# A change to a kernel

A Trainium2 kernel in Tile for eight cores. Each change is traced through the code before it is run; then its result is given, and at the end why.

## The inputs

From the reference program:

~~~python
D_MODEL = 1024
BATCH = 1
SEQ = 256
DEPTH = 2
N_A_LAYERS = DEPTH // 2
N_B_LAYERS = DEPTH - N_A_LAYERS
GDN_HEADS = 8
GDN_HEAD_DIM = D_MODEL // GDN_HEADS
GDN_WIDTH = GDN_HEADS * GDN_HEAD_DIM
CONV_K = 4
GDN_CHUNK = 64
A_IN_COLS = 4 * GDN_WIDTH + 2 * GDN_HEADS
MOBA_HEADS = 8
MOBA_HEAD_DIM = D_MODEL // MOBA_HEADS
MOBA_WIDTH = MOBA_HEADS * MOBA_HEAD_DIM
MOBA_BLOCK = 256
MOBA_TOP_K = 3
MOBA_Q_CHUNK = 32
DEEPNORM_ALPHA = (2 * DEPTH) ** 0.25
DEEPNORM_BETA = (8 * DEPTH) ** -0.25
LN_EPS = 1e-5
RMS_EPS = 1e-6
kernel_name = "yoco_gated_deltanet_moba_deepnorm"
_drawn_inputs = setup_float32
def setup_float32(seed: int = 0) -> dict:
    key = jax.random.key(0)
    ks = jax.random.split(key, 16)
    nrm = jax.random.normal
    f32 = jnp.float32
    x = nrm(ks[0], (BATCH, SEQ, D_MODEL), f32)
    a_w_in = nrm(ks[1], (N_A_LAYERS, D_MODEL, A_IN_COLS), f32) * D_MODEL ** -0.5
    a_conv_w = nrm(ks[2], (N_A_LAYERS, CONV_K, 3 * GDN_WIDTH), f32) * CONV_K ** -0.5
    a_A_log = jnp.log(jax.random.uniform(ks[3], (N_A_LAYERS, GDN_HEADS), f32, 1.0, 16.0))
    dt = jnp.exp(jax.random.uniform(ks[4], (N_A_LAYERS, GDN_HEADS), f32,
                                    math.log(1e-3), math.log(1e-1)))
    a_dt_bias = jnp.log(jnp.expm1(dt))
    a_norm_w = 1.0 + 0.02 * nrm(ks[5], (N_A_LAYERS, GDN_HEAD_DIM), f32)
    a_w_out = nrm(ks[6], (N_A_LAYERS, GDN_WIDTH, D_MODEL), f32) * GDN_WIDTH ** -0.5 * DEEPNORM_BETA
    a_ln_g = 1.0 + 0.02 * nrm(ks[7], (N_A_LAYERS, D_MODEL), f32)
    a_ln_b = 0.02 * nrm(ks[8], (N_A_LAYERS, D_MODEL), f32)
    b_w_kv = nrm(ks[9], (D_MODEL, 2 * MOBA_WIDTH), f32) * D_MODEL ** -0.5
    b_w_in = nrm(ks[10], (N_B_LAYERS, D_MODEL, 2 * MOBA_WIDTH), f32) * D_MODEL ** -0.5
    b_w_out = nrm(ks[11], (N_B_LAYERS, MOBA_WIDTH, D_MODEL), f32) * MOBA_WIDTH ** -0.5 * DEEPNORM_BETA
    b_ln_g = 1.0 + 0.02 * nrm(ks[12], (N_B_LAYERS, D_MODEL), f32)
    b_ln_b = 0.02 * nrm(ks[13], (N_B_LAYERS, D_MODEL), f32)
    return {"x": x, "a_w_in": a_w_in, "a_conv_w": a_conv_w, "a_A_log": a_A_log,
            "a_dt_bias": a_dt_bias, "a_norm_w": a_norm_w, "a_w_out": a_w_out,
            "a_ln_g": a_ln_g, "a_ln_b": a_ln_b, "b_w_kv": b_w_kv, "b_w_in": b_w_in,
            "b_w_out": b_w_out, "b_ln_g": b_ln_g, "b_ln_b": b_ln_b}
def setup_float32(seed=0):
    import zlib
    import numpy as np
    out = dict(_drawn_inputs(seed))
    spreads = {}
    factors = {'a_norm_w': 8.0, 'a_ln_g': 2.864, 'a_ln_b': 2.924, 'b_ln_g': 2.884, 'b_ln_b': 2.747}
    for name, (base, spread) in spreads.items():
        noise = np.random.default_rng([zlib.crc32(name.encode()), seed]).standard_normal(out[name].shape)
        drawn = base * np.exp(spread * noise) if base else spread * noise
        out[name] = __import__('jax').numpy.asarray(drawn.astype(out[name].dtype))
    for name, factor in factors.items():
        out[name] = (out[name] * factor).astype(out[name].dtype)
    return out
def setup_inputs():
    return {k: jnp.asarray(v).astype(jnp.bfloat16) for k, v in setup_float32(0).items()}
~~~

## The kernel

This version passes the check below.

~~~python
import numpy as np
import ml_dtypes
from concourse import mybir
import concourse.bass as bass
BF = mybir.dt.bfloat16
F32 = mybir.dt.float32
ACT = mybir.ActivationFunctionType
OP = mybir.AluOpType
AX = mybir.AxisListType
ET = mybir.EngineType
GROUPS = [list(range(8))]
ALPHA = float((2 * 2) ** 0.25)
SC = float(128 ** -0.5)
def input_shard_spec():
    return {}
def _consts():
    i = np.arange(128)
    I, J = i[:, None], i[None, :]
    low = I > J
    m2 = -1.0 * (low & (I // 2 == J // 2))
    m8 = -1.0 * (low & (I // 8 == J // 8) & (I // 2 != J // 2))
    m32 = -1.0 * (low & (I // 32 == J // 32) & (I // 8 != J // 8))
    m128 = -1.0 * (low & (I // 32 != J // 32))
    up = 1.0 * (J >= I)
    cneg = -1e30 * (J > I)
    b16 = np.concatenate([m2, m8, m32, m128, up, cneg], axis=1).astype(ml_dtypes.bfloat16)
    blk = ((1.0 / 1024) * (I % 32 == J % 32)).astype(np.float32)
    return b16, blk
def kernel(tc, ins, outs):
    nc = tc.nc
    out = outs[0]
    b16_np, blk_np = _consts()
    cb_d = nc.inline_tensor(b16_np, name="cb16")
    blk_d = nc.inline_tensor(blk_np, name="cblk")
    from contextlib import ExitStack
    with ExitStack() as st:
        sb = st.enter_context(tc.sbuf_pool(name="sb", bufs=1))
        ps = st.enter_context(tc.psum_pool(name="ps", bufs=1))
        st.enter_context(tc.manual_schedule(engines={ET.PE, ET.Activation, ET.DVE, ET.Pool, ET.SP}))
        def T(shape, dt, name):
            return sb.tile(shape, dt, name=name)
        def B(k, shape, name, dt=F32):
            return ps.tile(shape, dt, name=name, tag=f"b{k}", bufs=1)
        V, S, G, P, Y = nc.vector, nc.scalar, nc.gpsimd, nc.tensor, nc.sync
        x_sb = T([128, 4, 2, 256], BF, "x_sb")
        xv = ins["x"][0].rearrange("(a p) (q c) -> p q a c", p=128, c=256)
        Y.dma_start(out=x_sb[:, 0], in_=xv[:, 0])
        S.dma_start(out=x_sb[:, 1], in_=xv[:, 1])
        Y.dma_start(out=x_sb[:, 2], in_=xv[:, 2])
        S.dma_start(out=x_sb[:, 3], in_=xv[:, 3])
        dum = T([128, 512], BF, "dum")
        V.memset(dum[:], 0.0)
        pid = Y.partition_id()
        pidv = V.partition_id()
        WA = T([128, 4, 8, 128], BF, "WA")
        wav = ins["a_w_in"][0].rearrange("(a p) c -> p a c", p=128)
        a_off = [1024, 2048, 0, 3072]
        wab = T([128, 8, 16], BF, "wab")
        S.dma_start(out=wab[:], in_=ins["a_w_in"][0, :, 4096:4112].rearrange("(a p) c -> p a c", p=128))
        al = T([128, 2, 8], BF, "al")
        Y.dma_start(out=WA[:, 0, 0:4], in_=wav[:, 0:4, bass.ds(pid * 128 + a_off[0], 128)])
        cwr = T([4, 3, 128], BF, "cwr")
        cwv = ins["a_conv_w"][0].rearrange("j (s r) -> j s r", s=3)
        Y.dma_start(out=cwr[:], in_=cwv[:, :, bass.ds(pid * 128, 128)])
        Y.dma_start(out=WA[:, 0, 4:8], in_=wav[:, 4:8, bass.ds(pid * 128 + a_off[0], 128)])
        cb = T([128, 6, 128], BF, "cb")
        Y.dma_start(out=cb[:], in_=cb_d[:, :].rearrange("p (a c) -> p a c", c=128))
        M2, M8, M32, M128, UP, CNEG = (cb[:, k, :] for k in range(6))
        for s in (1, 2, 3):
            Y.dma_start(out=WA[:, s], in_=wav[:, :, bass.ds(pid * 128 + a_off[s], 128)])
        BLKt = T([128, 128], F32, "BLKt")
        Y.dma_start(out=BLKt[:], in_=blk_d[:, :])
        BLK = BLKt[:]
        nwr = T([1, 128], BF, "nwr")
        Y.dma_start(out=nwr[:], in_=ins["a_norm_w"][0:1, :])
        xres = T([128, 256], BF, "xres")
        Y.dma_start(out=xres[:], in_=ins["x"][0, bass.ds(pid * 32, 32), :].rearrange("t (j f) -> j t f", f=256))
        rows = T([128, 4, 256], BF, "rows")
        def load_rows(r, nm):
            Y.dma_start(out=rows[:, r, :], in_=ins[nm][0:1, :].rearrange("o (j f) -> j o f", f=256).to_broadcast([4, 32, 256]))
        WO1 = T([128, 8, 1024], BF, "WO1")
        wo1v = ins["a_w_out"][0].rearrange("(a p) c -> p a c", p=128)
        for a in range(4):
            Y.dma_start(out=WO1[:, 2 * a:2 * a + 2], in_=wo1v[:, 2 * a:2 * a + 2])
        WB = T([128, 4, 8, 128], BF, "WB")
        kvv = ins["b_w_kv"].rearrange("(a p) c -> p a c", p=128)
        qzv = ins["b_w_in"][0].rearrange("(a p) c -> p a c", p=128)
        Y.dma_start(out=WB[:, 0], in_=kvv[:, :, bass.ds(pid * 128, 128)])
        Y.dma_start(out=WB[:, 1], in_=qzv[:, :, bass.ds(pid * 128, 128)])
        Y.dma_start(out=WB[:, 2], in_=qzv[:, :, bass.ds(pid * 128 + 1024, 128)])
        Y.dma_start(out=WB[:, 3], in_=kvv[:, :, bass.ds(pid * 128 + 1024, 128)])
        load_rows(0, "a_ln_g")
        load_rows(1, "a_ln_b")
        WO2 = T([128, 8, 1024], BF, "WO2")
        wo2v = ins["b_w_out"][0].rearrange("(a p) c -> p a c", p=128)
        IDN = T([128, 128], BF, "IDN")
        G.memset(IDN[:], 0.0)
        G.affine_select(out=IDN[:], in_=IDN[:], compare_op=OP.not_equal, fill=1.0, base=0, pattern=[[-1, 128]], channel_multiplier=1)
        G.dma_start(out=al[:, 0, :], in_=ins["a_A_log"][0:1, :].partition_broadcast(128))
        G.dma_start(out=al[:, 1, :], in_=ins["a_dt_bias"][0:1, :].partition_broadcast(128))
        TRI = T([128, 128], F32, "TRI")
        G.memset(TRI[:], 1.0)
        G.affine_select(out=TRI[:], in_=TRI[:], compare_op=OP.is_ge, fill=0.0, base=0, pattern=[[1, 128]], channel_multiplier=-1)
        cst = T([128, 8], F32, "cst")
        V.memset(cst[:, 0:1], float(np.e))
        V.memset(cst[:, 1:2], 4e-6)
        V.memset(cst[:, 2:3], 0.0)
        V.memset(cst[:, 4:6], -0.5)
        V.memset(cst[:, 6:8], 0.5)
        ep = T([1, 2], F32, "ep")
        V.memset(ep[:, 0:1], 0.0)
        V.memset(ep[:, 1:2], 1e-5 / (ALPHA * ALPHA))
        onef = T([128, 128], F32, "onef")
        V.memset(onef[:], 1.0)
        ones = T([128, 1], BF, "ones")
        V.memset(ones[:], 1.0)
        onesq = T([128, 128], BF, "onesq")
        V.memset(onesq[:], 1.0)
        pre = T([128, 3, 260], BF, "pre")
        V.memset(pre[:, :, 0:4], 0.0)
        scr = T([128, 1], F32, "scr")
        S.activation(scr[:], cst[:, 2:3], ACT.Softplus)
        nw = [0]
        def warm(n, bk, cols=512):
            nw[0] += 1
            w = B(bk, [128, 512], f"wm{nw[0]}")
            for _ in range(n):
                P.matmul(w[:, 0:cols], dum[:, 0:128], dum[:, 0:cols], start=True, stop=True)
        def mm(o, *pairs):
            for n, (a, b) in enumerate(pairs):
                P.matmul(o, a[:], b[:], start=(n == 0), stop=(n == len(pairs) - 1))
        warm(4, 7)
        warm(1, 7, 128)
        xT = T([128, 8, 256], BF, "xT")
        for q in range(4):
            if q < 3:
                pt = B(q, [128, 2, 256], f"pt{q}", BF)
                pts = [pt[:, 0, :], pt[:, 1, :]]
            else:
                pts = [B(3 + c, [128, 256], f"pt3{c}", BF)[:] for c in range(2)]
            for c in range(2):
                for t in range(2):
                    P.transpose(pts[c][:, 128 * t:128 * t + 128], x_sb[:, q, t, 128 * c:128 * c + 128], IDN[:])
            if q < 3:
                V.tensor_copy(xT[:, 2 * q:2 * q + 2, :], pt[:])
            else:
                V.tensor_copy(xT[:, 6, :], pts[0])
                S.copy(xT[:, 7, :], pts[1])
        pg = B(0, [128, 2, 16], "pg")
        for t in range(2):
            for k in range(8):
                P.matmul(pg[:, t, :], xT[:, k, 128 * t:128 * t + 128], wab[:, k, :], start=(k == 0), stop=(k == 7))
        pcw = B(1, [128, 3, 4], "pcw", BF)
        ppk = B(2, [128, 256], "ppk")
        for k in range(4):
            P.matmul(ppk[:], WA[:, 0, k, :], xT[:, k, :], start=(k == 0), stop=False)
        for s in range(3):
            P.transpose(pcw[:, s, :], cwr[:, s, :], IDN[0:4, 0:4])
        for k in range(4, 8):
            P.matmul(ppk[:], WA[:, 0, k, :], xT[:, k, :], start=False, stop=(k == 7))
        alf = T([128, 2], F32, "alf")
        V.tensor_copy(alf[:], al[:, :, bass.ds(pidv, 1)].rearrange("p a o -> p (a o)"))
        ea = T([128, 1], F32, "ea")
        G.tensor_tensor(ea[:], cst[:, 0:1], alf[:, 0:1], OP.pow)
        ga = T([128, 2], F32, "ga")
        V.tensor_scalar(ga[:], pg[:, :, bass.ds(pidv + 8, 1)].rearrange("p a o -> p (a o)"), alf[:, 1:2], None, OP.add)
        gb = T([128, 2], F32, "gb")
        V.tensor_copy(gb[:], pg[:, :, bass.ds(pidv, 1)].rearrange("p a o -> p (a o)"))
        sp = T([128, 2], F32, "sp")
        S.activation(sp[:], ga[:], ACT.Softplus)
        tb = T([128, 2], F32, "tb")
        S.activation(tb[:], gb[:], ACT.Tanh, scale=0.5)
        gg = T([128, 2], F32, "gg")
        V.tensor_scalar(gg[:], sp[:], ea[:], -1.0, OP.mult, OP.mult)
        cw = T([128, 12], F32, "cw")
        cwb = T([128, 12], BF, "cwb")
        V.tensor_copy(cwb[:], pcw[:].rearrange("p s j -> p (s j)"))
        V.tensor_copy(cw[:], pcw[:].rearrange("p s j -> p (s j)"))
        diag = T([128, 3, 4, 128], BF, "diag")
        def mkdiag(s, j0, j1):
            G.tensor_tensor(diag[:, s, j0:j1, :], IDN[:].unsqueeze(1).to_broadcast([128, j1 - j0, 128]),
                            cwb[:, 4 * s + j0:4 * s + j1].unsqueeze(2).to_broadcast([128, j1 - j0, 128]), OP.mult)
        mkdiag(1, 2, 4)
        for j in range(2):
            V.tensor_scalar(diag[:, 1, j, :], IDN[:], cw[:, 4 + j:5 + j], None, OP.mult)
        mkdiag(2, 0, 4)
        mkdiag(0, 0, 4)
        V.tensor_copy(pre[:, 0, 4:260], ppk[:])
        gbc = [gg[:, t:t + 1].to_broadcast([128, 128]) for t in range(2)]
        pgr = [B(7, [128, 128], "pgr0"), B(3, [128, 128], "pgr1")]
        pgc = B(6, [128, 2], "pgc")
        P.matmul(pgc[:, 0:1], TRI[:], gg[:, 0:1], start=True, stop=True)
        P.matmul(pgc[:, 1:2], onef[:], gg[:, 0:1], start=True, stop=False)
        P.matmul(pgc[:, 1:2], TRI[:], gg[:, 1:2], start=False, stop=True)
        P.matmul(pgr[0][:], gbc[0], TRI[:], start=True, stop=True)
        pck = B(2, [128, 256], "pck")
        for j in range(4):
            P.matmul(pck[:], diag[:, 1, j, :], pre[:, 0, 1 + j:257 + j], start=(j == 0), stop=(j == 3))
        P.matmul(pgr[1][:], gbc[0], onef[:], start=True, stop=False)
        P.matmul(pgr[1][:], gbc[1], TRI[:], start=False, stop=True)
        gcc = T([128, 2], F32, "gcc")
        ngc = T([128, 2], F32, "ngc")
        V.tensor_scalar_mul(ngc[:], pgc[:], -1.0)
        V.tensor_copy(gcc[:], pgc[:])
        beta = T([128, 2], F32, "beta")
        V.tensor_scalar(beta[:], tb[:], 0.5, 0.5, OP.mult, OP.add)
        dl = T([128, 2, 128], F32, "dl")
        E = T([128, 2, 128], BF, "E")
        BD10 = T([128, 128], BF, "BD10")
        DT = T([128, 3, 128], BF, "DT")
        thk = T([128, 256], F32, "thk")
        S.activation(dl[:, 0, :], pgr[0][:], ACT.Abs, bias=ngc[:, 0:1])
        S.activation(E[:, 0, :], dl[:, 0, :], ACT.Exp, scale=-1.0)
        S.activation(thk[:], pck[:], ACT.Tanh, scale=0.5)
        S.activation(dl[:, 1, :], pgr[1][:], ACT.Abs, bias=ngc[:, 1:2])
        S.activation(E[:, 1, :], dl[:, 1, :], ACT.Exp, scale=-1.0)
        S.activation(BD10[:], pgr[0][:], ACT.Exp, scale=-1.0, bias=gcc[:, 1:2])
        S.activation(DT[:, 2, :], pgr[1][:], ACT.Exp, bias=ngc[:, 0:1])
        sT = T([128, 2, 256], BF, "sT")
        kT, qT = sT[:, 0, :], sT[:, 1, :]
        EM = T([128, 2, 2, 128], BF, "EM")
        Eb = T([128, 2, 128], BF, "Eb")
        k2 = T([128, 256], BF, "k2")
        V.scalar_tensor_tensor(EM[:, 0, 0, :], E[:, 0, :], beta[:, 0:1], M2, OP.mult, OP.mult)
        V.scalar_tensor_tensor(EM[:, 1, 0, :], E[:, 0, :], beta[:, 0:1], M8, OP.mult, OP.mult)
        V.scalar_tensor_tensor(kT, thk[:], 1.0, pck[:], OP.add, OP.mult)
        V.tensor_tensor(k2[:], kT, kT, OP.mult)
        pss = B(5, [128, 2], "pss")
        pG = [B(4, [128, 2, 128], "pG0"), B(6, [128, 128], "pG1")]
        P.matmul(pss[:, 0:2], onef[0:1, :], cst[0:1, 1:2].to_broadcast([1, 2]), start=True, stop=False)
        ppv = B(0, [128, 256], "ppv")
        for k in range(8):
            P.matmul(ppv[:], WA[:, 1, k, :], xT[:, k, :], start=(k == 0), stop=(k == 7))
        kt = [kT[:, 0:128], kT[:, 128:256]]
        mm(pG[0][:, 0, :], (kt[0], kt[0]))
        for t in range(2):
            P.matmul(pss[:, t:t + 1], k2[:, 128 * t:128 * t + 128], ones[:], start=False, stop=(t == 1))
        mm(pG[1][:], (kt[1], kt[1]))
        mm(pG[0][:, 1, :], (kt[1], kt[0]))
        ppq = B(1, [128, 256], "ppq")
        for k in range(8):
            P.matmul(ppq[:], WA[:, 2, k, :], xT[:, k, :], start=(k == 0), stop=(k == 7))
        rc = T([128, 2], F32, "rc")
        for n, m in enumerate([M2, M8]):
            V.scalar_tensor_tensor(EM[:, n, 1, :], E[:, 1, :], beta[:, 1:2], m, OP.mult, OP.mult)
        V.reciprocal(rc[:], pss[:])
        C2 = [T([128, 128], BF, f"C2_{t}") for t in range(2)]
        C2t = [T([128, 128], BF, f"C2t_{t}") for t in range(2)]
        C8 = [T([128, 128], BF, f"C8_{t}") for t in range(2)]
        Ak = T([128, 2, 128], BF, "Ak")
        for t in range(2):
            G.tensor_scalar(Eb[:, t, :], E[:, t, :], beta[:, t:t + 1], None, OP.mult)
        S.activation(Ak[:, 1, :], pG[1][:], ACT.Copy, scale=rc[:, 1:2])
        V.scalar_tensor_tensor(C2[0][:], pG[0][:, 0, :], rc[:, 0:1], EM[:, 0, 0, :], OP.mult, OP.mult)
        V.transpose(C2t[0][:], C2[0][:])
        V.scalar_tensor_tensor(C8[0][:], pG[0][:, 0, :], rc[:, 0:1], EM[:, 1, 0, :], OP.mult, OP.mult)
        V.tensor_tensor(C2[1][:], Ak[:, 1, :], EM[:, 0, 1, :], OP.mult)
        V.transpose(C2t[1][:], C2[1][:])
        V.tensor_tensor(C8[1][:], Ak[:, 1, :], EM[:, 1, 1, :], OP.mult)
        S.copy(pre[:, 1, 4:260], ppv[:])
        X, Xt = [0, 0], [0, 0]
        for t in range(2):
            X[t], Xt[t] = T([128, 128], BF, f"X2_{t}"), T([128, 128], BF, f"X2t_{t}")
        for t in range(1):
            G.tensor_tensor(X[t][:], C2[t][:], IDN[:], OP.add)
            G.tensor_tensor(Xt[t][:], C2t[t][:], IDN[:], OP.add)
        Cm = T([128, 2, 2, 128], BF, "Cm")
        C10 = T([128, 128], BF, "C10")
        nb1 = T([128, 1], F32, "nb1")
        H = {}
        def f_ak():
            S.activation(Ak[:, 0, :], pG[0][:, 0, :], ACT.Copy, scale=rc[:, 0:1])
            G.tensor_tensor(Ak[:], Ak[:], Eb[:], OP.mult)
            G.tensor_tensor(Cm[:, 0], Ak[:], M32.unsqueeze(1).to_broadcast([128, 2, 128]), OP.mult)
            G.tensor_tensor(rk[:], rc[:], cst[:, 6:8], OP.pow)
            G.tensor_tensor(bvk[:], rk[:], beta[:], OP.mult)
            G.tensor_tensor(Cm[:, 1], Ak[:], M128.unsqueeze(1).to_broadcast([128, 2, 128]), OP.mult)
            G.tensor_tensor(DT[:, 0:2, :], E[:], UP.unsqueeze(1).to_broadcast([128, 2, 128]), OP.mult)
        rk = T([128, 2], F32, "rk")
        bvk = T([128, 2], F32, "bvk")
        def f_vconv():
            H["pcv"] = B(0, [128, 2, 128], "pcv")
            for t in range(2):
                for j in range(4):
                    P.matmul(H["pcv"][:, t, :], pre[:, 1, 1 + j + 128 * t:129 + j + 128 * t], diag[:, 2, j, :], start=(j == 0), stop=(j == 3))
            H["thv"] = T([128, 2, 128], F32, "thv")
            S.activation(H["thv"][:], H["pcv"][:], ACT.Tanh, scale=0.5)
        bv = T([128, 2, 128], BF, "bv")
        def f_v2():
            vs = T([128, 2, 128], F32, "vs")
            V.scalar_tensor_tensor(vs[:], H["thv"][:], 1.0, H["pcv"][:], OP.add, OP.mult)
            for t in range(2):
                G.tensor_scalar(bv[:, t, :], vs[:, t, :], bvk[:, t:t + 1], None, OP.mult)
        def f_qpre():
            S.copy(pre[:, 2, 4:260], ppq[:])
        def f_c10():
            V.tensor_scalar_mul(nb1[:], beta[:, 1:2], -1.0)
            V.tensor_scalar(BD10[:], BD10[:], nb1[:], None, OP.mult)
            V.scalar_tensor_tensor(C10[:], pG[0][:, 1, :], rc[:, 1:2], BD10[:], OP.mult, OP.mult)
        def f_qconv():
            H["pcq"] = B(1, [128, 256], "pcq")
            for j in range(4):
                P.matmul(H["pcq"][:], diag[:, 0, j, :], pre[:, 2, 1 + j:257 + j], start=(j == 0), stop=(j == 3))
            H["thq"] = T([128, 256], F32, "thq")
            S.activation(H["thq"][:], H["pcq"][:], ACT.Tanh, scale=0.5)
        q2 = T([128, 256], BF, "q2")
        def f_q2():
            V.scalar_tensor_tensor(qT, H["thq"][:], 1.0, H["pcq"][:], OP.add, OP.mult)
            S.activation(q2[:], qT, ACT.Square, scale=0.256)
        PT = T([128, 3, 128], BF, "PT")
        def f_pP():
            H["pP"] = B(4, [128, 3, 128], "pP")
            for n, (j, i) in enumerate([(0, 0), (1, 1), (0, 1)]):
                P.matmul(H["pP"][:, n, :], kT[:, 128 * j:128 * j + 128], qT[:, 128 * i:128 * i + 128], start=True, stop=True)
        def f_pt():
            V.tensor_tensor(PT[:], H["pP"][:], DT[:], OP.mult)
        eps2 = T([128, 2], F32, "eps2")
        nwf = T([128, 1], F32, "nwf")
        def f_eps():
            H["pe2"] = pe2 = B(6, [128, 3], "pe2")
            for t in range(2):
                P.matmul(pe2[:, t:t + 1], q2[:, 128 * t:128 * t + 128], ones[:], start=True, stop=True)
            P.matmul(pe2[:, 2:3], nwr[:], ones[0:1, :], start=True, stop=True)
        def f_eps2():
            pe2 = H["pe2"]
            V.tensor_scalar_add(eps2[:], pe2[:, 0:2], 2.62144e-7)
            V.tensor_scalar_mul(nwf[:], pe2[:, 2:3], 0.5 * float(128 ** 0.5) / ALPHA)
        def f_zproj(t):
            def f():
                if t == 0:
                    H["pz"] = B(0, [128, 2, 128], "pz")
                for k in range(8):
                    P.matmul(H["pz"][:, t, :], xT[:, k, 128 * t:128 * t + 128], WA[:, 3, k, :], start=(k == 0), stop=(k == 7))
                if t == 1:
                    H["thz"] = T([128, 2, 128], F32, "thz")
                    S.activation(H["thz"][:], H["pz"][:], ACT.Tanh, scale=0.5)
            return f
        zs = T([128, 2, 128], F32, "zs")
        def f_z2():
            V.scalar_tensor_tensor(zs[:], H["thz"][:], 1.0, H["pz"][:], OP.add, OP.mult)
        plan = {"N0": [f_ak, f_qpre], "Y0": [f_vconv], "X0": [f_qconv, f_c10], "N1": [f_v2], "Y1": [f_zproj(0), f_q2],
                "X1": [f_pP, f_zproj(1)], "N2": [f_pt, f_eps], "Y2": [f_z2], "L0": [f_eps2]}
        def fill(key):
            for f in plan[key]:
                f()
        BV, BS = (2, 5), (3, 7)
        def sbt(name, t):
            return T([128, 128], BF, f"{name}_{t}")
        N, Nt, R, Yy, Yt = [0, 0], [0, 0], [0, 0], [0, 0], [0, 0]
        for lv in range(3):
            for t in range(2):
                C = C8[t][:] if lv == 0 else Cm[:, lv - 1, t, :]
                pv, px = B(BV[t], [128, 128], f"pNt{lv}_{t}"), B(BS[t], [128, 128], f"pN{lv}_{t}")
                if lv == 0:
                    mm(px[:], (IDN, C), (C2t[t], C))
                    mm(pv[:], (C, IDN), (C, C2t[t]))
                else:
                    mm(pv[:], (C, Xt[t]))
                    mm(px[:], (Xt[t], C))
                N[t], Nt[t] = sbt(f"N{lv}", t), sbt(f"Nt{lv}", t)
                V.tensor_copy(Nt[t][:], pv[:])
                S.copy(N[t][:], px[:])
                if lv == 0 and t == 1:
                    V.tensor_tensor(X[t][:], C2[t][:], IDN[:], OP.add)
                    V.tensor_tensor(Xt[t][:], C2t[t][:], IDN[:], OP.add)
            fill(f"N{lv}")
            for t in range(2):
                last = lv == 2 and t == 1
                pv, px = B(BV[t], [128, 128], f"pY{lv}_{t}"), B(BS[t], [128, 3, 128], f"pR{lv}_{t}")
                mm(pv[:], (Nt[t], X[t]))
                mm(px[:, 0, :], (N[t], Nt[t]))
                mm(px[:, 1, :], (IDN, Xt[t]), (X[t], Nt[t]))
                if last:
                    mm(px[:, 2, :], (Nt[t], N[t]))
                RY = T([128, 3, 128], BF, f"RY{lv}_{t}")
                Yy[t] = sbt(f"Y{lv}", t)
                V.tensor_tensor(Yy[t][:], pv[:], X[t][:], OP.add)
                n = 3 if last else 2
                S.copy(RY[:, 0:n, :], px[:, 0:n, :])
                R[t], Yt[t] = RY[:, 0, :], RY[:, 1, :]
                if last:
                    N2 = RY[:, 2, :]
            fill(f"Y{lv}")
            if lv == 2:
                break
            for t in range(2):
                pv, px = B(BV[t], [128, 128], f"pXt{lv}_{t}"), B(BS[t], [128, 128], f"pX{lv}_{t}")
                mm(pv[:], (Yy[t], R[t]))
                mm(px[:], (IDN, Yy[t]), (R[t], Yy[t]))
                X[t], Xt[t] = sbt(f"X{lv}", t), sbt(f"Xt{lv}", t)
                V.tensor_tensor(Xt[t][:], pv[:], Yt[t], OP.add)
                S.copy(X[t][:], px[:])
            fill(f"X{lv}")
        pk1 = B(7, [128, 2, 128], "pk1")
        py0 = B(5, [128, 2, 128], "py0")
        PT00, PT11, PT01 = PT[:, 0, :], PT[:, 1, :], PT[:, 2, :]
        mm(py0[:, 0, :], (Yt[0], bv[:, 0, :]))
        mm(py0[:, 1, :], (Yt[1], bv[:, 1, :]))
        mm(pk1[:, 0, :], (Yt[1], C10))
        mm(pk1[:, 1, :], (IDN, PT11), (N2, PT11))
        y0 = T([128, 2, 128], BF, "y0")
        KQ = T([128, 2, 128], BF, "KQ")
        warm(2, 6)
        V.tensor_copy(y0[:], py0[:])
        S.copy(KQ[:], pk1[:])
        fill("L0")
        pu = B(2, [128, 2, 128], "pu")
        pm = B(3, [128, 128], "pm")
        mm(pu[:, 0, :], (R[0], y0[:, 0, :]))
        mm(pu[:, 1, :], (R[1], y0[:, 1, :]))
        mm(pm[:], (IDN, PT01), (KQ[:, 0, :], KQ[:, 1, :]))
        U = T([128, 2, 128], BF, "U")
        M1 = T([128, 128], BF, "M1")
        V.tensor_tensor(U[:], pu[:], y0[:], OP.add)
        S.copy(M1[:], pm[:])
        warm(2, 6)
        pO = [B(5, [128, 128], "pO0"), B(7, [128, 128], "pO1")]
        mm(pO[0][:], (PT00, U[:, 0, :]))
        mm(pO[1][:], (M1, U[:, 0, :]), (PT11, U[:, 1, :]))
        warm(8, 6)
        CA = 160
        HC = [slice(0, CA), slice(CA, 256)]
        ss = T([128, 2], F32, "ss")
        rr = T([128, 2], F32, "rr")
        se = T([128, 2], F32, "se")
        oS = T([128, 8, 32], BF, "oS")
        dr = T([128, 2, 128], BF, "dr")
        og = T([128, 2, 128], BF, "og")
        jk = [T([128, 128], BF, f"jk{t}") for t in range(2)]
        S.activation(jk[0][:], pO[0][:], ACT.Square, accum_out=ss[:, 0:1])
        S.activation(jk[1][:], pO[1][:], ACT.Square, accum_out=ss[:, 1:2])
        V.tensor_tensor(se[:], ss[:], eps2[:], OP.add)
        G.tensor_tensor(rr[:], se[:], cst[:, 4:6], OP.pow)
        for t in range(2):
            V.tensor_tensor(og[:, t, :], pO[t][:], zs[:, t, :], OP.mult)
        V.tensor_scalar(dr[:, 0, :], IDN[:], rr[:, 0:1], None, OP.mult)
        V.tensor_scalar(dr[:, 1, :], IDN[:], rr[:, 1:2], None, OP.mult)
        for t in range(2):
            poT = B(2 + t, [128, 128], f"poT{t}")
            P.matmul(poT[:], og[:, t, :], dr[:, t, :], start=True, stop=True)
            dst = oS[:, 4 * t:4 * t + 4, :].rearrange("p s t -> p (s t)")
            if t == 0:
                S.activation(dst, poT[:], ACT.Copy, scale=nwf[:])
            else:
                V.tensor_scalar(dst, poT[:], nwf[:], None, OP.mult)
        def alltoall(dst, src):
            with tc.collective(replica_groups=GROUPS, shared_outs=[dst[:]], sems=1) as cc:
                (recv,) = cc.sems
                inc = cc.remote_dma_broadcast_einops(dst[:], src[:], remote_sem=recv, rearrange="R p S f -> S p R f")
                cc.wait_inc(recv, inc, acquire=[dst[:]])
        def allgather(dsts, srcs, pat):
            with tc.collective(replica_groups=GROUPS, shared_outs=[d[:] for d in dsts], sems=len(dsts)) as cc:
                incs = [cc.remote_dma_broadcast_einops(d[:], s[:], remote_sem=r, repeat=pat) for d, s, r in zip(dsts, srcs, cc.sems)]
                for d, r, i in zip(dsts, cc.sems, incs):
                    cc.wait_inc(r, i, acquire=[d[:]])
        oR = T([128, 8, 32], BF, "oR")
        alltoall(oR, oS)
        S.activation(scr[:], cst[:, 0:1], ACT.Sqrt)
        def out_proj(src, W, py):
            for c in range(2):
                for h in range(8):
                    for j in range(4):
                        P.matmul(py[c][32 * j:32 * j + 32, :], src[:, h, :], W[:, h, 256 * j + HC[c].start:256 * j + HC[c].stop],
                                 start=False, stop=(h == 7))
        py1 = [B(4 + c, [128, HC[c].stop - HC[c].start], f"py1{c}") for c in range(2)]
        for c in range(2):
            P.matmul(py1[c][:], IDN[:], xres[:, HC[c]], start=True, stop=False)
        pxt = [B(c, [128, 128], f"pxt{c}") for c in range(2)]
        for c in range(2):
            P.matmul(pxt[c][:], rows[:, 1, 128 * c:128 * c + 128], IDN[:], start=True, stop=False)
        warm(5, 6)
        out_proj(oR, WO1, py1)
        V.tensor_copy(WO2[:, 0:4, 0:1], oR[:, 0, 0:4].unsqueeze(2))
        for a in range(2):
            Y.dma_start(out=WO2[:, 2 * a:2 * a + 2], in_=wo2v[:, 2 * a:2 * a + 2])
        def ln_stats(py, name, bk, fills):
            st_ = T([128, 2, 2], F32, "st" + name)
            pst = B(bk, [128, 2], "pst" + name)
            P.matmul(pst[:], onef[0:1, :], ep[0:1, :], start=True, stop=False)
            for c in range(2):
                n = HC[c].stop - HC[c].start
                junk = T([128, n], BF, f"jk{name}{c}")
                if c == 0:
                    V.reduce_sum(st_[:, c, 0:1], py[c][:], axis=AX.X)
                    S.activation(junk[:], py[c][:], ACT.Square, accum_out=st_[:, c, 1:2])
                else:
                    junk2 = T([128, n], F32, f"jl{name}{c}")
                    V.tensor_scalar(junk2[:], py[c][:], 1.0, None, OP.mult, OP.add, accum_out=st_[:, c, 0:1])
                    V.scalar_tensor_tensor(junk[:], junk2[:], 1.0, junk2[:], OP.mult, OP.mult, accum_out=st_[:, c, 1:2])
                P.matmul(pst[:], BLK, st_[:, c, :], start=False, stop=(c == 1))
                if fills[c]:
                    warm(fills[c], 7)
            nmv = T([128, 1], F32, "nmv" + name)
            nme = T([128, 1], F32, "nme" + name)
            V.tensor_scalar(nme[:], pst[:, 0:1], pst[:, 0:1], -1.0, OP.mult, OP.mult)
            V.tensor_scalar(nmv[:], pst[:, 0:1], -1.0, None, OP.mult)
            sd = T([128, 1], F32, "sd" + name)
            S.activation(sd[:], pst[:, 1:2], ACT.Sqrt, bias=nme[:])
            return nmv, sd
        nmv1, sd1 = ln_stats(py1, "1", 3, (1, 5))
        rs1 = T([128, 1], F32, "rs1")
        ub = T([128, 256], BF, "ub")
        dl1 = T([128, 128], BF, "dl1")
        def centred(o, py, nmv, gain, c):
            V.scalar_tensor_tensor(o[:, HC[c]], py[c][:], nmv[:], gain[:, HC[c]], OP.add, OP.mult)
        centred(ub, py1, nmv1, rows[:, 0, :], 0)
        V.reciprocal(rs1[:], sd1[:])
        V.tensor_scalar(dl1[:], IDN[:], rs1[:], None, OP.mult)
        centred(ub, py1, nmv1, rows[:, 0, :], 1)
        xall = [T([128, 4, 8, 32], BF, f"xall{c}") for c in range(2)]
        xnT = [T([128, 4, 32], BF, f"xnT{c}") for c in range(2)]
        for c in range(2):
            P.matmul(pxt[c][:], ub[:, 128 * c:128 * c + 128], dl1[:], start=False, stop=True)
            dst = xnT[c][:].rearrange("p j t -> p (j t)")
            if c == 0:
                V.tensor_copy(dst, pxt[c][:])
            else:
                S.copy(dst, pxt[c][:])
        S.activation(scr[:], cst[:, 2:3], ACT.Exp)
        allgather(xall, xnT, "R p j t -> S p j R t")
        warm(7, 7)
        x1 = T([128, 256], F32, "x1")
        u1 = T([128, 256], F32, "u1")
        x1h = T([128, 256], BF, "x1h")
        x1l = T([128, 256], BF, "x1l")
        for c in range(2):
            centred(u1, py1, nmv1, rows[:, 0, :], c)
        V.scalar_tensor_tensor(x1[:], u1[:], rs1[:], rows[:, 1, :], OP.mult, OP.add)
        V.tensor_copy(x1h[:], x1[:])
        V.tensor_tensor(x1l[:], x1[:], x1h[:], OP.subtract)
        pS0 = B(4, [128, 128], "pS0")
        pS1 = B(6, [128, 256], "pS1")
        P.matmul(pS0[:], IDN[:], CNEG, start=True, stop=False)
        P.matmul(pS1[:, 128:256], IDN[:], CNEG, start=True, stop=False)
        pk = B(0, [128, 256], "pk")
        pq = B(1, [128, 256], "pq")
        pvb = B(2, [128, 2, 128], "pvb")
        pz2 = B(3, [128, 256], "pz2")
        def flat(c, j):
            return xall[c][:, j].rearrange("p r t -> p (r t)")
        def proj(p, s, c):
            for j in range(4):
                P.matmul(p[:], WB[:, s, 2 * j + c, :], flat(c, j), start=(c == 0 and j == 0), stop=(c == 1 and j == 3))
        def projv(t):
            for k in range(8):
                P.matmul(pvb[:, t, :], xall[k % 2][:, k // 2, 4 * t:4 * t + 4, :].rearrange("p r t -> p (r t)"), WB[:, 3, k, :],
                         start=(k == 0), stop=(k == 7))
        V.tensor_copy(WO2[:, 4:8, 0:1], xall[1][:, 0, 0, 0:4].unsqueeze(2))
        for a in range(2, 4):
            Y.dma_start(out=WO2[:, 2 * a:2 * a + 2], in_=wo2v[:, 2 * a:2 * a + 2])
        load_rows(2, "b_ln_g")
        load_rows(3, "b_ln_b")
        proj(pk, 0, 0)
        proj(pq, 1, 0)
        proj(pk, 0, 1)
        proj(pq, 1, 1)
        kq = T([128, 2, 256], BF, "kq")
        V.tensor_copy(kq[:, 0, :], pk[:])
        S.activation(kq[:, 1, :], pq[:], ACT.Copy, scale=SC)
        proj(pz2, 2, 0)
        kb = [kq[:, 0, 0:128], kq[:, 0, 128:256]]
        qb = [kq[:, 1, 0:128], kq[:, 1, 128:256]]
        P.matmul(pS0[:], qb[0], kb[0], start=False, stop=True)
        P.matmul(pS1[:, 128:256], qb[1], kb[1], start=False, stop=True)
        P.matmul(pS1[:, 0:128], qb[1], kb[0], start=True, stop=True)
        nm = T([128, 2], BF, "nm")
        V.reduce_max(nm[:, 0:1], pS0[:], axis=AX.X, negate=True)
        V.reduce_max(nm[:, 1:2], pS1[:], axis=AX.X, negate=True)
        proj(pz2, 2, 1)
        thz2 = T([128, 256], F32, "thz2")
        zs2 = T([128, 256], F32, "zs2")
        S.activation(thz2[:], pz2[:], ACT.Tanh, scale=0.5)
        V.scalar_tensor_tensor(zs2[:], thz2[:], 1.0, pz2[:], OP.add, OP.mult)
        nmb = [nm[:, t:t + 1].to_broadcast([128, 128]) for t in range(2)]
        pTs = B(0, [128, 3, 128], "pTs")
        for n, (j, i) in enumerate([(0, 0), (0, 1), (1, 1)]):
            P.matmul(pTs[:, n, :], kb[j], qb[i], start=True, stop=False)
            if i == j:
                P.matmul(pTs[:, n, :], CNEG, IDN[:], start=False, stop=False)
            P.matmul(pTs[:, n, :], nmb[i], IDN[:], start=False, stop=True)
        PT2 = T([128, 3, 128], BF, "PT2")
        S.activation(PT2[:, 0, :], pTs[:, 0, :], ACT.Exp)
        S.activation(PT2[:, 1:3, :], pTs[:, 1:3, :], ACT.Exp)
        projv(0)
        projv(1)
        vB = T([128, 2, 128], BF, "vB")
        V.tensor_copy(vB[:], pvb[:])
        zr = T([128, 256], F32, "zr")
        psm = [B(1, [128, 128], "psm0"), B(3, [128, 128], "psm1")]
        rcs = T([128, 2, 128], F32, "rcs")
        oneb = onesq[:]
        pO2 = [B(5, [128, 128], "pO20"), B(7, [128, 128], "pO21")]
        mm(psm[0][:], (oneb, PT2[:, 0, :]))
        mm(pO2[0][:], (vB[:, 0, :], PT2[:, 0, :]))
        mm(psm[1][:], (oneb, PT2[:, 1, :]), (oneb, PT2[:, 2, :]))
        mm(pO2[1][:], (vB[:, 0, :], PT2[:, 1, :]), (vB[:, 1, :], PT2[:, 2, :]))
        oS2 = T([128, 8, 32], BF, "oS2")
        for t in range(2):
            V.reciprocal(rcs[:, t, :], psm[t][:])
            V.tensor_tensor(zr[:, 128 * t:128 * t + 128], zs2[:, 128 * t:128 * t + 128], rcs[:, t, :], OP.mult)
            V.scalar_tensor_tensor(oS2[:, 4 * t:4 * t + 4, :].rearrange("p s t -> p (s t)"), pO2[t][:], 0.5 / ALPHA,
                                   zr[:, 128 * t:128 * t + 128], OP.mult, OP.mult)
        S.activation(scr[:], cst[:, 0:1], ACT.Sqrt)
        oR2 = T([128, 8, 32], BF, "oR2")
        alltoall(oR2, oS2)
        py2 = [B(2 + c, [128, HC[c].stop - HC[c].start], f"py2{c}") for c in range(2)]
        for c in range(2):
            P.matmul(py2[c][:], IDN[:], x1h[:, HC[c]], start=True, stop=False)
            P.matmul(py2[c][:], IDN[:], x1l[:, HC[c]], start=False, stop=False)
        warm(3, 6)
        out_proj(oR2, WO2, py2)
        nmv2, sd2 = ln_stats(py2, "2", 4, (0, 0))
        u2 = T([128, 256], F32, "u2")
        rs2 = T([128, 1], F32, "rs2")
        for c in range(2):
            centred(u2, py2, nmv2, rows[:, 2, :], c)
        V.reciprocal(rs2[:], sd2[:])
        x2 = T([128, 256], BF, "x2")
        V.scalar_tensor_tensor(x2[:], u2[:], rs2[:], rows[:, 3, :], OP.mult, OP.add)
        xo = T([128, 8, 256], BF, "xo")
        blocks = [slice(32 * j, 32 * j + 32) for j in range(4)]
        allgather([xo[b] for b in blocks], [x2[b] for b in blocks], "R p f -> S p R f")
        ov = out[0].rearrange("(r t) (j f) -> j t r f", t=32, f=256)
        for j in range(4):
            Y.dma_start(out=ov[j], in_=xo[blocks[j]])
~~~

## The check

Each version is built for the chip and then run in the instruction-level simulator with its race detector on. The run must end, and the outputs must be finite and agree with the reference within bounds. A version can fail by a data race, a semaphore race, a deadlock, NaN or inf, wrong values, a read of memory that it has not written, or a refusal by the build. The simulator fills memory that was never written with NaN and refuses most reads of bytes that still belong to an earlier tile. Tile gives a tile its slot at its first write; tiles of one tag take their slots in the order in which the code first writes them, while other ready work may be reordered; a deadlock over slots is found when the kernel is built.

## Change 1, to the kernel above

~~~diff
--- before.py
+++ after.py
@@ -400,7 +400,7 @@
         mm(pk1[:, 1, :], (IDN, PT11), (N2, PT11))
         y0 = T([128, 2, 128], BF, "y0")
         KQ = T([128, 2, 128], BF, "KQ")
-        warm(2, 6)
+        warm(2, 1)
         V.tensor_copy(y0[:], py0[:])
         S.copy(KQ[:], pk1[:])
         fill("L0")
@@ -413,11 +413,11 @@
         M1 = T([128, 128], BF, "M1")
         V.tensor_tensor(U[:], pu[:], y0[:], OP.add)
         S.copy(M1[:], pm[:])
-        warm(2, 6)
+        warm(2, 1)
         pO = [B(5, [128, 128], "pO0"), B(7, [128, 128], "pO1")]
         mm(pO[0][:], (PT00, U[:, 0, :]))
         mm(pO[1][:], (M1, U[:, 0, :]), (PT11, U[:, 1, :]))
-        warm(8, 6)
+        warm(6, 6)
         CA = 160
         HC = [slice(0, CA), slice(CA, 256)]
         ss = T([128, 2], F32, "ss")
@@ -453,6 +453,10 @@
                 incs = [cc.remote_dma_broadcast_einops(d[:], s[:], remote_sem=r, repeat=pat) for d, s, r in zip(dsts, srcs, cc.sems)]
                 for d, r, i in zip(dsts, cc.sems, incs):
                     cc.wait_inc(r, i, acquire=[d[:]])
+        def stat_bank(name, bk):
+            pst = B(bk, [128, 2], "pst" + name)
+            P.matmul(pst[:], onef[0:1, :], ep[0:1, :], start=True, stop=False)
+            return pst
         oR = T([128, 8, 32], BF, "oR")
         alltoall(oR, oS)
         S.activation(scr[:], cst[:, 0:1], ACT.Sqrt)
@@ -468,15 +472,14 @@
         pxt = [B(c, [128, 128], f"pxt{c}") for c in range(2)]
         for c in range(2):
             P.matmul(pxt[c][:], rows[:, 1, 128 * c:128 * c + 128], IDN[:], start=True, stop=False)
+        pst1 = stat_bank("1", 3)
         warm(5, 6)
         out_proj(oR, WO1, py1)
         V.tensor_copy(WO2[:, 0:4, 0:1], oR[:, 0, 0:4].unsqueeze(2))
         for a in range(2):
             Y.dma_start(out=WO2[:, 2 * a:2 * a + 2], in_=wo2v[:, 2 * a:2 * a + 2])
-        def ln_stats(py, name, bk, fills):
+        def ln_stats(py, name, pst, fill):
             st_ = T([128, 2, 2], F32, "st" + name)
-            pst = B(bk, [128, 2], "pst" + name)
-            P.matmul(pst[:], onef[0:1, :], ep[0:1, :], start=True, stop=False)
             for c in range(2):
                 n = HC[c].stop - HC[c].start
                 junk = T([128, n], BF, f"jk{name}{c}")
@@ -488,8 +491,8 @@
                     V.tensor_scalar(junk2[:], py[c][:], 1.0, None, OP.mult, OP.add, accum_out=st_[:, c, 0:1])
                     V.scalar_tensor_tensor(junk[:], junk2[:], 1.0, junk2[:], OP.mult, OP.mult, accum_out=st_[:, c, 1:2])
                 P.matmul(pst[:], BLK, st_[:, c, :], start=False, stop=(c == 1))
-                if fills[c]:
-                    warm(fills[c], 7)
+            if fill:
+                warm(fill, 7)
             nmv = T([128, 1], F32, "nmv" + name)
             nme = T([128, 1], F32, "nme" + name)
             V.tensor_scalar(nme[:], pst[:, 0:1], pst[:, 0:1], -1.0, OP.mult, OP.mult)
@@ -497,7 +500,7 @@
             sd = T([128, 1], F32, "sd" + name)
             S.activation(sd[:], pst[:, 1:2], ACT.Sqrt, bias=nme[:])
             return nmv, sd
-        nmv1, sd1 = ln_stats(py1, "1", 3, (1, 5))
+        nmv1, sd1 = ln_stats(py1, "1", pst1, 4)
         rs1 = T([128, 1], F32, "rs1")
         ub = T([128, 256], BF, "ub")
         dl1 = T([128, 128], BF, "dl1")
@@ -517,8 +520,9 @@
             else:
                 S.copy(dst, pxt[c][:])
         S.activation(scr[:], cst[:, 2:3], ACT.Exp)
-        allgather(xall, xnT, "R p j t -> S p j R t")
-        warm(7, 7)
+        halves = [(c, slice(2 * h, 2 * h + 2)) for c in range(2) for h in range(2)]
+        allgather([xall[c][:, h] for c, h in halves], [xnT[c][:, h] for c, h in halves], "R p j t -> S p j R t")
+        warm(5, 7)
         x1 = T([128, 256], F32, "x1")
         u1 = T([128, 256], F32, "u1")
         x1h = T([128, 256], BF, "x1h")
@@ -534,70 +538,77 @@
         P.matmul(pS1[:, 128:256], IDN[:], CNEG, start=True, stop=False)
         pk = B(0, [128, 256], "pk")
         pq = B(1, [128, 256], "pq")
-        pvb = B(2, [128, 2, 128], "pvb")
+        pvb = [B(2, [128, 128], "pvb0"), B(7, [128, 128], "pvb1")]
         pz2 = B(3, [128, 256], "pz2")
-        def flat(c, j):
-            return xall[c][:, j].rearrange("p r t -> p (r t)")
-        def proj(p, s, c):
-            for j in range(4):
-                P.matmul(p[:], WB[:, s, 2 * j + c, :], flat(c, j), start=(c == 0 and j == 0), stop=(c == 1 and j == 3))
+        def proj(p, s, c, h):
+            for j in (2 * h, 2 * h + 1):
+                P.matmul(p[:], WB[:, s, 2 * j + c, :], xall[c][:, j].rearrange("p r t -> p (r t)"),
+                         start=(c == 0 and j == 0), stop=(c == 1 and j == 3))
         def projv(t):
             for k in range(8):
-                P.matmul(pvb[:, t, :], xall[k % 2][:, k // 2, 4 * t:4 * t + 4, :].rearrange("p r t -> p (r t)"), WB[:, 3, k, :],
+                P.matmul(pvb[t][:], xall[k % 2][:, k // 2, 4 * t:4 * t + 4, :].rearrange("p r t -> p (r t)"), WB[:, 3, k, :],
                          start=(k == 0), stop=(k == 7))
+        for c in range(2):
+            for h in range(2):
+                proj(pk, 0, c, h)
+                proj(pq, 1, c, h)
         V.tensor_copy(WO2[:, 4:8, 0:1], xall[1][:, 0, 0, 0:4].unsqueeze(2))
         for a in range(2, 4):
             Y.dma_start(out=WO2[:, 2 * a:2 * a + 2], in_=wo2v[:, 2 * a:2 * a + 2])
         load_rows(2, "b_ln_g")
         load_rows(3, "b_ln_b")
-        proj(pk, 0, 0)
-        proj(pq, 1, 0)
-        proj(pk, 0, 1)
-        proj(pq, 1, 1)
         kq = T([128, 2, 256], BF, "kq")
         V.tensor_copy(kq[:, 0, :], pk[:])
         S.activation(kq[:, 1, :], pq[:], ACT.Copy, scale=SC)
-        proj(pz2, 2, 0)
+        proj(pz2, 2, 0, 0)
+        proj(pz2, 2, 0, 1)
         kb = [kq[:, 0, 0:128], kq[:, 0, 128:256]]
         qb = [kq[:, 1, 0:128], kq[:, 1, 128:256]]
         P.matmul(pS0[:], qb[0], kb[0], start=False, stop=True)
         P.matmul(pS1[:, 128:256], qb[1], kb[1], start=False, stop=True)
         P.matmul(pS1[:, 0:128], qb[1], kb[0], start=True, stop=True)
-        nm = T([128, 2], BF, "nm")
+        nm = T([128, 2], F32, "nm")
         V.reduce_max(nm[:, 0:1], pS0[:], axis=AX.X, negate=True)
         V.reduce_max(nm[:, 1:2], pS1[:], axis=AX.X, negate=True)
-        proj(pz2, 2, 1)
+        proj(pz2, 2, 1, 0)
+        proj(pz2, 2, 1, 1)
+        Pe = T([128, 3, 128], BF, "Pe")
+        sm = T([128, 2], F32, "sm")
+        S.activation(Pe[:, 0, :], pS0[:], ACT.Exp, bias=nm[:, 0:1], accum_out=sm[:, 0:1])
+        S.activation(Pe[:, 1:3, :].rearrange("p a b -> p (a b)"), pS1[:], ACT.Exp, bias=nm[:, 1:2], accum_out=sm[:, 1:2])
         thz2 = T([128, 256], F32, "thz2")
         zs2 = T([128, 256], F32, "zs2")
+        zr = T([128, 256], F32, "zr")
         S.activation(thz2[:], pz2[:], ACT.Tanh, scale=0.5)
+        rsm = T([128, 2], F32, "rsm")
+        dgs = T([128, 2, 128], BF, "dgs")
+        vB = T([128, 2, 128], BF, "vB")
+        PT2 = T([128, 3, 128], BF, "PT2")
+        pT0 = B(0, [128, 2, 128], "pT0")
+        pT1 = B(1, [128, 128], "pT1")
+        pbc = B(4, [128, 2, 128], "pbc")
+        projv(0)
+        mm(pT0[:, 0, :], (Pe[:, 0, :], IDN))
+        projv(1)
+        mm(pT1[:], (Pe[:, 1, :], IDN))
+        mm(pT0[:, 1, :], (Pe[:, 2, :], IDN))
+        V.reciprocal(rsm[:, 0:1], sm[:, 0:1])
+        V.tensor_copy(vB[:, 0, :], pvb[0][:])
+        V.tensor_scalar(dgs[:, 0, :], IDN[:], rsm[:, 0:1], None, OP.mult)
+        V.reciprocal(rsm[:, 1:2], sm[:, 1:2])
         V.scalar_tensor_tensor(zs2[:], thz2[:], 1.0, pz2[:], OP.add, OP.mult)
-        nmb = [nm[:, t:t + 1].to_broadcast([128, 128]) for t in range(2)]
-        pTs = B(0, [128, 3, 128], "pTs")
-        for n, (j, i) in enumerate([(0, 0), (0, 1), (1, 1)]):
-            P.matmul(pTs[:, n, :], kb[j], qb[i], start=True, stop=False)
-            if i == j:
-                P.matmul(pTs[:, n, :], CNEG, IDN[:], start=False, stop=False)
-            P.matmul(pTs[:, n, :], nmb[i], IDN[:], start=False, stop=True)
-        PT2 = T([128, 3, 128], BF, "PT2")
-        S.activation(PT2[:, 0, :], pTs[:, 0, :], ACT.Exp)
-        S.activation(PT2[:, 1:3, :], pTs[:, 1:3, :], ACT.Exp)
-        projv(0)
-        projv(1)
-        vB = T([128, 2, 128], BF, "vB")
-        V.tensor_copy(vB[:], pvb[:])
-        zr = T([128, 256], F32, "zr")
-        psm = [B(1, [128, 128], "psm0"), B(3, [128, 128], "psm1")]
-        rcs = T([128, 2, 128], F32, "rcs")
-        oneb = onesq[:]
-        pO2 = [B(5, [128, 128], "pO20"), B(7, [128, 128], "pO21")]
-        mm(psm[0][:], (oneb, PT2[:, 0, :]))
+        V.tensor_scalar(dgs[:, 1, :], IDN[:], rsm[:, 1:2], None, OP.mult)
+        for t in range(2):
+            P.matmul(pbc[:, t, :], onesq[:], dgs[:, t, :], start=True, stop=True)
+        S.copy(vB[:, 1, :], pvb[1][:])
+        V.tensor_copy(PT2[:, 0:2, :], pT0[:])
+        S.copy(PT2[:, 2, :], pT1[:])
+        pO2 = [B(5, [128, 128], "pO20"), B(6, [128, 128], "pO21")]
         mm(pO2[0][:], (vB[:, 0, :], PT2[:, 0, :]))
-        mm(psm[1][:], (oneb, PT2[:, 1, :]), (oneb, PT2[:, 2, :]))
-        mm(pO2[1][:], (vB[:, 0, :], PT2[:, 1, :]), (vB[:, 1, :], PT2[:, 2, :]))
+        mm(pO2[1][:], (vB[:, 0, :], PT2[:, 2, :]), (vB[:, 1, :], PT2[:, 1, :]))
+        V.tensor_tensor(zr[:], zs2[:], pbc[:].rearrange("p a b -> p (a b)"), OP.mult)
         oS2 = T([128, 8, 32], BF, "oS2")
         for t in range(2):
-            V.reciprocal(rcs[:, t, :], psm[t][:])
-            V.tensor_tensor(zr[:, 128 * t:128 * t + 128], zs2[:, 128 * t:128 * t + 128], rcs[:, t, :], OP.mult)
             V.scalar_tensor_tensor(oS2[:, 4 * t:4 * t + 4, :].rearrange("p s t -> p (s t)"), pO2[t][:], 0.5 / ALPHA,
                                    zr[:, 128 * t:128 * t + 128], OP.mult, OP.mult)
         S.activation(scr[:], cst[:, 0:1], ACT.Sqrt)
@@ -607,9 +618,10 @@
         for c in range(2):
             P.matmul(py2[c][:], IDN[:], x1h[:, HC[c]], start=True, stop=False)
             P.matmul(py2[c][:], IDN[:], x1l[:, HC[c]], start=False, stop=False)
-        warm(3, 6)
+        pst2 = stat_bank("2", 4)
+        warm(6, 6)
         out_proj(oR2, WO2, py2)
-        nmv2, sd2 = ln_stats(py2, "2", 4, (0, 0))
+        nmv2, sd2 = ln_stats(py2, "2", pst2, 0)
         u2 = T([128, 256], F32, "u2")
         rs2 = T([128, 1], F32, "rs2")
         for c in range(2):
~~~

### Trace

1. The diff, hunk by hunk.
- Two `warm(2, 6)` become `warm(2, 1)`, and `warm(8, 6)` becomes `warm(6, 6)`: tags b1 and b6.
- `stat_bank` is new. It allocates `pst` and issues its seed matmul; `pst1` (b3) now comes before `out_proj`.
- `ln_stats` takes `pst` and one `fill`, with its warm-ups (b7) after the loop.
- The middle all-gather goes from two transfers to four, over `xall[c][:, 2h:2h+2]`, with four semaphores; `warm(7, 7)` becomes `warm(5, 7)`.
- `pvb` splits into b2 and b7. `proj` takes a half index `h`, and the `pk`/`pq` projections move above the `WO2` touch.
- `nm` becomes F32. The scores `pS0` and `pS1` are exponentiated directly into `Pe` with sums `sm`, then transposed through `pT0` (b0) and `pT1` (b1). Reciprocals are spread through `dgs` and `pbc` (b4). `pO21` moves to b6.
- `pst2` (b4) is seeded before `out_proj`, and `warm(3, 6)` becomes `warm(6, 6)`.

2. The moved warm-ups. Does bank 1 still hold live data? Its tile then is `pcq`. Its readers are the Tanh in `f_qconv` (key X0) and `V.scalar_tensor_tensor(qT, H["thq"][:], 1.0, H["pcq"][:] ...)` in `f_q2` (key Y1). Both are issued levels earlier than `warm(2, 1)`, and neither needs a later PE instruction. The next b1 tile is `pxt1`, first written after the second warm-up. The b6 warm-up waits for `f_eps2` to read `pe2`. That DVE work needs only `q2` and earlier PE work, so no wait points backwards.

3. `pst1` in b3. The preceding tile is `poT1`, read by `V.tensor_scalar(dst, poT[:], nwf[:] ...)` into `oS`, which precedes the all-to-all. The seed `start=True, stop=False` now stays open across `out_proj`. Could another start clear its bits? The Trainium skill's PSUM page gives the reach of a start as the 2 KiB bank on the written quadrants. Between seed and `P.matmul(pst[:], BLK, st_[:, c, :], start=False ...)`, PE writes b6 (`warm(5, 6)`) and b4/b5 (`py1`). Nothing writes b3. The group finishes as before, and `pz2` takes b3 only after `nme`, `nmv` and `sd` have read `pst1`.

4. `warm(fill, 7)` with fill 4, then `warm(5, 7)`. The last real b7 tile was `pO1`, read by Square and the `og` multiply. Then `pvb1` takes b7 at `projv(1)`, after both warm-ups on the same engine. With `fill` 0 in the second call, no tile is made. Closed.

5. The four-way gather. `halves` is (0, 0:2), (0, 2:4), (1, 0:2), (1, 2:4). Each source is `[128,2,32]` and each destination `[128,2,8,32]`, so "R p j t -> S p j R t" gives p=128, j=2, R=8, t=32. The four destinations cover j 0..3 of both tiles with no overlap. Can one increment satisfy another wait? `sems=len(dsts)` gives 4; each transfer in the zip has its own `r`, and each wait pairs that `r` with its own `i`. The sources `xnT[c]` are completely written by the two copies from `pxt`. Several slices of one tile as `shared_outs` also occur in the final gather over `xo[b]`, there cut by partition and here along the free dimension. The collective's internal handling is not printed; on the printed lines regions and semaphores are disjoint.

6. The `proj` loop. First trip (c=0, h=0): j=0 starts, j=1 accumulates. (0,1): j=2,3. (1,0): j=0,1. Last (1,1): j=2 and j=3, the latter with stop. That is eight products with weights `2*j+c` = 0,2,4,6,1,3,5,7, each once. `pk` and `pq` alternate but occupy b0 and b1, so neither start clears the other. `pz2` gets (0,0),(0,1), then scores, then (1,0),(1,1). The interposed scores write b4 and b6 only, so b3 keeps its bits. The `WO2` touch still reads `xall[1][:, 0, 0, 0:4]`, which lies in half (1,0), already acquired.

7. Scores. `pS0` gets the CNEG seed plus q0·k0. `pS1[:, 128:256]` gets its seed plus q1·k1, and finally `pS1[:, 0:128]` starts its own group. That late start clears bits of b6 but not data, and the right half is complete, so its values stand. The seed is `IDN`ᵀ·CNEG, negative where key index exceeds query index, the right orientation with queries on partitions.
`reduce_max(... negate=True)` writes both F32 columns of `nm` before the Exps use them as `[128,1]` bias. Masked entries become exp of about -1e30, which is 0, so no inf arises. Each row's maximum entry becomes exp(0) = 1, so `sm` is at least near 1 and the reciprocal is finite. Does `accum_out` need a cleared `sm`? `ss` is likewise never set before `accum_out=ss[:, 0:1]`, and the activation tables page describes the output as the sum along the free dimension.

8. Transposes and indices. `mm(pT0[:, 0, :], (Pe[:, 0, :], IDN))` is Peᵀ·I: keys on partitions, queries along the free axis. `Pe[1]` is (q1,k0) and goes to `pT1`; `Pe[2]` is (q1,k1) and goes to `pT0[:,1]`. The copies give `PT2[0]`=k0q0, `PT2[1]`=k1q1, `PT2[2]`=k0q1. Are the last two swapped in use? `mm(pO2[1][:], (vB[:, 0, :], PT2[:, 2, :]), (vB[:, 1, :], PT2[:, 1, :]))` pairs v0 with k0q1 and v1 with k1q1: correct. The second start in `pT0` clears bits only; the first 128 columns are finished.

9. Normalisation. `dgs[:, t, :]` is diag(1/sum), and `onesq`ᵀ·diag puts rsm[q] in column q on every partition. `zs2` is [feature, token], so `zs2 * pbc` scales each token correctly. The reciprocal is rounded to bf16, a relative error up to about 2⁻⁸, the same size as the rounding of `PT2` and `vB`. Only the rounding margin is exposed here; `nm` itself is now more precise.

10. Operand rules. `V.tensor_tensor(zr[:], zs2[:], pbc...)` has one PSUM input, within the VectorE limit. `zs2` and `oS2` also have one each. No GpSimd compute instruction is added. The new PSUM tiles are F32 and within 1 KiB. All starts are at partition 0, so the quadrant hang on VectorE is not touched.

11. Bank succession and ordering in the attention part.
- b0: `pk` (read by the DVE copy), then `pT0`.
- b1: `pq` (read by ScalarE), then `pT1`.
- b4: `py1[0]`, `pS0`, `pbc`, `pst2`.
- b6: `pS1`, `pO21`, then `warm(6, 6)`.
- b2: `pvb0`, then `py20`; b3: `pz2`, then `py21`.
Could the in-order queues form a ring? PE runs `projv(0)`, `pT0[0]`, `projv(1)`, `pT1`, `pT0[1]`, `pbc`, `pO2`. DVE runs rsm0, vB0, dgs0, rsm1, zs2, dgs1, PT2, zr. ScalarE runs Exp, Exp, Tanh, vB1, PT2[2]. `pbc` needs dgs1, which needs `thz2` and `pvb0`, all issued earlier by engines not awaiting `pbc`. `pO2` needs the copies, which need only `pT0`, `pT1` and `pvb`. `zr` follows `pbc`. The ring does not close.

12. First reads and space. `onesq` is set near the top. `Pe`, `sm`, `rsm`, `dgs`, `PT2` and both halves of `vB` are written before use. The removed names `flat`, `psm`, `rcs`, `nmb`, `pTs` have no printed reader left. SBUF changes by about a kilobyte at most.

13. Weighing. No step found a fault. The riskiest new access is the free-dimension slicing of `xall` into four remote transfers, closed by `zip(dsts, srcs, cc.sems)` giving each slice its own semaphore and acquire. Next comes the bf16 reciprocal in `dgs`, of ordinary bf16 size. The forecast is that the version builds, runs to the end and agrees with the reference.

Verdict before the run: it passes the check (chance of passing: 88 in 100).

### Result

The version passed the check.

## Why change 1 passed

A near version read memory that it had not written, or went out of bounds:

~~~text
concourse.bass_interp.WorkerFailure: Worker process crashed during simulation: 1 (exit code 1), 2 (exit code 1), 3 (exit code 1), 4 (exit code 1), 5 (exit code 1), 6 (exit code 1), 7 (exit code 1), 8 (exit code 1)
Worker 1 raised RuntimeError: Attempt to read data for sbuf tensor dgs_855 (id: 150) accessed memory that's uninitialized
(The other workers' errors are in this exception's `raised`, and on stderr.)
~~~

From that version to this one:

~~~diff
--- before.py
+++ after.py
@@ -593,6 +593,4 @@
         mm(pT1[:], (Pe[:, 1, :], IDN))
         mm(pT0[:, 1, :], (Pe[:, 2, :], IDN))
-        for t in range(2):
-            P.matmul(pbc[:, t, :], onesq[:], dgs[:, t, :], start=True, stop=True)
         V.reciprocal(rsm[:, 0:1], sm[:, 0:1])
         V.tensor_copy(vB[:, 0, :], pvb[0][:])
@@ -601,4 +599,6 @@
         V.scalar_tensor_tensor(zs2[:], thz2[:], 1.0, pz2[:], OP.add, OP.mult)
         V.tensor_scalar(dgs[:, 1, :], IDN[:], rsm[:, 1:2], None, OP.mult)
+        for t in range(2):
+            P.matmul(pbc[:, t, :], onesq[:], dgs[:, t, :], start=True, stop=True)
         S.copy(vB[:, 1, :], pvb[1][:])
         V.tensor_copy(PT2[:, 0:2, :], pT0[:])
~~~

The place that could break most easily is the loop over `pbc`, whose moving operand is `dgs[:, t, :]`. `dgs` is a new tile with two writers: `V.tensor_scalar(dgs[:, 0, :], IDN[:], rsm[:, 0:1], None, OP.mult)` and its twin for `dgs[:, 1, :]`. In this version both stand before `P.matmul(pbc[:, t, :], onesq[:], dgs[:, t, :], start=True, stop=True)`, so each matmul has a writer in the code to wait for.

In the near version the same loop stood directly after `mm(pT0[:, 1, :], (Pe[:, 2, :], IDN))`, ahead of both writers and both reciprocals. A dependency is drawn from accesses already traced, so a read with no earlier writer gets no wait on a later one. PE then read bytes never written. The message names `dgs_855` as uninitialized; it does not name the instruction, but the moved loop is the only reader of `dgs`. The rule comes from the message and from the order of the code.

Moving the loop down closes no ring: `zs2` and the `dgs` writers need `thz2`, `pz2` and `rsm`, none of which needs `pbc`. `zr`, the only reader of `pbc`, comes later.

On a chip. No chip run of this version is shown, and a pass in the simulator leaves that open.

The trace in hindsight. Steps 11 and 12 decided it: step 11 puts the `dgs` writers before `pbc`, and step 12 says `dgs` is "written before use". Step 12's space bound holds on recount: `Pe` 768, `dgs` 512, `sm` 8, `rsm` 8 and 4 more for `nm` make 1300 bytes per partition, against 1024 for the removed `rcs`, a net 276 before padding. Step 5 left the collective's inside open; the acquire of each slice holds its readers until that slice's count arrives, and the pass settles it in the simulator. The pass also settles step 9's doubt about the bf16 reciprocal, for these inputs.

To carry over. When a change adds a small staging tile whose writer and reader sit on different engines, check that each slice's writer stands above its first reader in the code, since a read placed earlier waits for nothing.
